# A change to a kernel

A Trainium2 kernel in raw Bass. Each change is traced through the code before it is run; then its result is given, and at the end why.

## The inputs

From the reference program:

~~~python
D_MODEL = 1024
BATCH = 1
SEQ = 512
DEPTH = 2
N_MIXERS = 2
SSM_GROUP = 16
SSM_GROUPS = D_MODEL // SSM_GROUP
SSM_STATE = 64
DT_MIN = 1e-3
DT_MAX = 1e-1
SSM_C_STD = 0.5
SB_HEADS = 16
SB_HEAD_DIM = D_MODEL // SB_HEADS
Q_BLOCK = 128
FFN_HIDDEN = -(-8 * D_MODEL // (3 * 256)) * 256
DEEPNORM_ALPHA = (2 * DEPTH) ** 0.25
DEEPNORM_BETA = (8 * DEPTH) ** -0.25
LN_EPS = 1e-5
N_SSM_LAYERS = (DEPTH + 1) // 2
N_SB_LAYERS = DEPTH // 2
A_GROUPS = 8
A_GROUP_DIM = 64
A_WIDTH = A_GROUPS * A_GROUP_DIM
A_CHUNK = 128
B_HEADS = 8
B_HEAD_DIM = 64
B_WIDTH = B_HEADS * B_HEAD_DIM
B_BRANCHES = ((128, 1), (512, 4), (2048, 16))
B_BLOCK = 128
C_HEADS = 4
C_DK = 128
C_DV = 256
C_GATE_RANK = 16
C_TAU = 16.0
C_CHUNK = 64
D_FF = 2816
CONV_W = 3
EPS = 1e-6
NEG = -1e30
N_EVEN = (DEPTH + 1) // 2
N_ODD = DEPTH // 2
EVEN_IN = 2 * A_WIDTH + 3 * B_WIDTH
ODD_IN = 2 * C_HEADS * C_DK + 2 * C_HEADS * C_DV + C_GATE_RANK
_drawn_inputs = setup_inputs
def setup_inputs(seed=0):
    out = dict(first_inputs(seed))
    for name, value in second_inputs(seed + 1).items():
        if name != "x":
            out[name + "_2"] = value
    return out
def setup_inputs(seed=0):
    import zlib
    import numpy as np
    out = dict(_drawn_inputs(seed))
    spreads = {}
    factors = {'ssm_a_re': 8.0,
     'ev_a_ln_g_2': 3.069,
     'ev_a_ln_b_2': 8.0,
     'ev_q_g_2': 8.0,
     'ev_k_g_2': 8.0,
     'ffn_conv_b_2': 6.837}
    for name, (base, spread) in spreads.items():
        noise = np.random.default_rng([zlib.crc32(name.encode()), seed]).standard_normal(out[name].shape)
        drawn = base * np.exp(spread * noise) if base else spread * noise
        out[name] = __import__('jax').numpy.asarray(drawn.astype(out[name].dtype))
    for name, factor in factors.items():
        out[name] = (out[name] * factor).astype(out[name].dtype)
    return out
~~~

## The kernel

This version passes the check below. Parts that the changes do not touch are left out, as marked.

~~~python
import math
from contextlib import ExitStack
import concourse.bass as bass
from concourse import mybir
ALU = mybir.AluOpType
ACT = mybir.ActivationFunctionType
AX = mybir.AxisListType
F32 = mybir.dt.float32
F32R = mybir.dt.float32r
I32 = mybir.dt.int32
P = 128
SEQ = 512
D = 1024
DC = D // P
# ... lines 15 to 35 left out
GLA_HEADS, GLA_CHUNK, GLA_DV, GATE_RANK = 4, 64, 256, 16
GLA_CHUNKS = SEQ // GLA_CHUNK
GLA_TAU = 16.0
TAPS = 3
# ... lines 40 to 69 left out
def build_blocks(nc, t, out):
    ST = plan_stages()
    run = list(ST)
    with ExitStack() as ctx:
        top = [nc.sbuf_base]
        arena_size = (nc.sbuf_usable_end - nc.sbuf_base) // 64 * 64 - 64
        ctx.enter_context(nc.sbuf_tensor("arena", [P, arena_size // 4], F32))
        arena0 = (top[0] + 31) // 32 * 32
        top[0] = arena0
        def at(name, shape, offset, dtype=F32):
            return nc.alloc_sbuf_tensor_at(name, shape, dtype, offset=offset)
        def new(name, shape, dtype=F32):
            words = 1
            for n in shape[1:]:
                words *= n
            here = top[0]
            top[0] = here + (words * 4 + 31) // 32 * 32
            assert top[0] <= arena0 + arena_size, (name, top[0])
            return at(name, shape, here, dtype), here
        def sem(name):
# ... lines 90 to 95 stand in the diff
        xhi, xhi_at = new("x_hi", [P, DC, SEQ], F32R)
        xlo, _ = new("x_lo", [P, DC, SEQ], F32R)
        res, res_at = new("residual", [P, DC, SEQ])
        hhi, hid_at = new("hidden_hi", [P, FC, SEQ], F32R)
        hlo, _ = new("hidden_lo", [P, FC, SEQ], F32R)
        tmp_a, tmp_at = new("tmp_a", [P, 2, SEQ])
        tmp_b, _ = new("tmp_b", [P, 2, SEQ])
        tmp_c, _ = new("tmp_c", [P, 2, SEQ])
        sq, _ = new("squares", [P, 2, SEQ])
        ident, _ = new("ident", [P, P])
        ones_mean, _ = new("ones_mean", [P, P])
        ones, _ = new("ones", [P, P])
        eps_ln, _ = new("eps_ln", [P, 1])
        eps_rms, _ = new("eps_rms", [P, 1])
        one_col, _ = new("one_col", [P, 1])
        pool_pad, _ = new("pool_pad", [P, 1])
        marks, _ = new("marks", [P, 16])
        NROW = 12 * DC
        CROW = (TAPS + 1) * FC
        SROW = 8
        prm, _ = new("params", [P, NROW + 2 * CROW + SROW])
        def tap(layer, k, m):
            return prm[:, bass.ds(m + (NROW + layer * CROW + k * FC), 1)]
        small0 = NROW + 2 * CROW
        gate_bias = prm[:, small0:small0 + GLA_HEADS]
        head_gain = prm[:, small0 + 4:small0 + 6]
        q_gain, k_gain = prm[:, small0 + 6:small0 + 7], prm[:, small0 + 7:small0 + 8]
# ... lines 123 to 129 stand in the diff
        small_st = at("small_rows", [SROW, P], wst_at + 12 * KB + 1536)
        xnat = at("x_natural", [P, TAU, 512], hid_at + 72 * KB)
        w_re = at("cl_re", [P, PAIRS, LAGS, GH], hid_at)
        w_im = at("cl_im_neg", [P, PAIRS, LAGS, GH], hid_at + 18 * KB)
        toe = at("toeplitz", [P, GROUPS, P], hid_at + 36 * KB)
        v_tmp = at("v_tmp", [P, 2, 4, TAU, GH], hid_at + 68 * KB)
        uu = at("u_chunks", [P, GROUPS, NCH], res_at)
        vt = [at("bl_rows0", [P, 2, 4, P], wst_at), at("bl_rows1", [P, 2, 4, P], tmp_at + 8 * KB)]
        v_buf = at("bl_piece", [P, 2, 2, 4, TAU * GH], tmp_at)
        k_rows = at("k_rows", [P, 16, P], tmp_at + 8 * KB)
        w_tmp = at("w_tmp", [P, 4, LAGS, GH], tmp_at + 13 * KB + 512)
        b_st = at("b_stage", [PAIRS, 2, 2 * GP * GH], whi_at)
        c_st = at("c_stage", [P, 2, 8, 2, GP], whi_at + 16 * KB)
        states = at("states", [P, NCH + 1, 2, PAIRS], whi_at)
        seg_pow = at("segment_powers", [P, 2, SEGS, 2, PAIRS], hid_at + 68 * KB)
        s_tmp = at("state_tmp", [P, SEGS * (SEGS - 1) // 2 * 2 * PAIRS], tmp_at)
        a_st = at("a_stage", [PAIRS, 3, 2 * GP], whi_at + 24 * KB)
        dt_st = at("dt_stage", [PAIRS, 2], whi_at + 26 * KB - 512)
        sp_ = at("ssm_scalars", [P, 24, PAIRS], whi_at + 26 * KB)
# ... lines 149 to 169 left out
        after, _ = new("mask_after", [P, P])
# ... lines 171 to 229 left out
        ld_a, ld_b, ld_c, ld_x, ld_d, ld_prm = (sem(f"ld_{n}") for n in "a b c x d prm".split())
        consts, dve_link, act_link = sem("consts"), sem("dve_link"), sem("act_link")
# ... lines 232 to 241 left out
        x_ready, x_permuted = sem("x_ready"), sem("x_permuted")
        ln_sums, ln_xc, ln_sq, ln_sq_used, ln_n, ln_a, ln_hi = (
            sem(n) for n in "ln_sums ln_xc ln_sq ln_sq_used ln_n ln_a ln_hi".split())
        shift_done, ln_shifted, dev_sq, ln_m2, ln_var = (
            sem(n) for n in "shift_done ln_shifted dev_sq ln_m2 ln_var".split())
# ... lines 247 to 260 left out
        ek_done, gq_done, en_done, gkt_done, last_done, es_done, gks_done, tr_k, kt_copied, at_done, at_ready = (
            sem(n) for n in ("ek_done gq_done en_done gkt_done last_done es_done gks_done tr_k kt_copied at_done at_ready").split())
        kv_done, st_ready, st_link, go_done, go_copied, go_sq, go_ms, go_link, go_hi, go_ready = (
            sem(n) for n in ("kv_done st_ready st_link go_done go_copied go_sq go_ms go_link go_hi go_ready").split())
        conv_a, conv_b, rms_t, tr_out, out_rows = (
            sem(n) for n in "conv_a conv_b rms_t tr_out out_rows".split())
        acc_link = sem("acc_link")
        mask_ones, mask_rounded = sem("mask_ones"), sem("mask_rounded")
        prm_copied, out_done = sem("prm_copied"), sem("out_done")
        block = ctx.enter_context(nc.Block())
        def linker(eng, s):
            count = [0]
            def link(ins):
                count[0] += 1
                ins.then_inc(s, 1)
                eng.wait_ge(s, count[0])
            return link
        norm_stage = {0: "ssm_out", 1: "down0", 2: "w_o", 3: "down1", 5: "ev_out", 6: "cdown0", 7: "od_out"}
        def chunk_done(n, c):
            return ST[norm_stage[n]].evac0 + c + 1
# ... lines 281 to 287 stand in the diff
            if name == "glu":
                return wcols(t["ssm_w_glu"][0], i * 256 + (first * 256 + (1 - half) * D))
            if name in ("ssm_out", "w_o", "ev_out", "od_out"):
                w = {"ssm_out": "ssm_w_out", "w_o": "sb_w_o", "ev_out": "ev_w_out_2", "od_out": "od_w_out_2"}[name]
                return wcols(t[w][0], i * 512 + half * 256)
            if name in ("gu0", "gu1"):
                return wcols(t["ffn_w_gu"][int(name[-1])], i * 256 + half * FFN)
            if name in ("conv0", "conv1"):
                return wcols(t["ffn_w_up_2" if half else "ffn_w_gate_2"][int(name[-1])], i * 256)
            if name in ("down0", "down1", "cdown0", "cdown1"):
                w = t["ffn_w_down_2" if name[0] == "c" else "ffn_w_down"][int(name[-1])]
                rows = w.rearrange("(k p) n -> p k n", p=P)[:, half * DOWN_K:(half + 1) * DOWN_K]
                return rows[:, :, bass.ds(i * P, P)]
            w, col = {
                "q": ("sb_w_qkv", 0), "k": ("sb_w_qkv", D), "v": ("sb_w_qkv", 2 * D),
                "ev_u": ("ev_w_in_2", 0), "ev_v": ("ev_w_in_2", 512), "ev_qk": ("ev_w_in_2", 1024),
                "ev_vb": ("ev_w_in_2", 2048),
                "od_q": ("od_w_in_2", 0), "od_k": ("od_w_in_2", 512), "od_v": ("od_w_in_2", 1024), "od_r": ("od_w_in_2", 2048),
            }[name]
# ... lines 307 to 317 left out
        def _(sp):
# ... lines 319 to 354 left out
            for name in run:
                st = ST[name]
                first = 1 if st.it0 == 0 else 0
                if first:
                    for half in range(2):
                        sp.dma_start(tile_view(wst, name, half), tile_source(name, 0, half)).then_inc(w_landed[half], 16)
                with sp.Fori(0, st.iters - first) as i:
                    for half in range(2):
                        source = tile_source(name, i, half, first)
                        sp.wait_ge(wlo_done, i * 2 + ((st.it0 + first) * 2 + half - 1))
# ... lines 365 to 370 left out
        def _(pool):
# ... lines 372 to 414 left out
            pool.wait_ge(tr_x, 8)
            pool.wait_ge(tr_u, 8)
            pool.wait_ge(ld_d, 32)
            nc.gpsimd.tensor_tensor(xnat[:, :, :], xnat[:, :, :], d_bc[:, :].unsqueeze(1).to_broadcast([P, TAU, 512]),
                                    ALU.mult).then_inc(xd_ready, 1)
            sum_link = linker(pool, acc_link)
            def split_last(n):
                st = ST[norm_stage[n]]
                pool.wait_ge(whi_done, (st.it0 + st.iters) * 2 + 2)
                sum_link(nc.gpsimd.tensor_tensor(wlo[:, 1, :], wst[:, 1, :], whi[:, 1, :].bitcast(F32), ALU.subtract))
            def deviation_sums(n):
                pool.wait_ge(evac_done, chunk_done(n, 1))
                sum_link(nc.gpsimd.tensor_tensor(acc, res[:, 0, :], res[:, 1, :], ALU.add))
                pool.wait_ge(shift_done, n + 1)
                for c in range(1, DC - 1):
                    if c < 4:
                        pool.wait_ge(ln_shifted, n * DC + c + 1)
                    else:
                        pool.wait_ge(evac_done, chunk_done(n, c))
# ... lines 434 to 443 stand in the diff
                    pool.wait_ge(evac_done, chunk_done(n, c))
                    chunk = res[:, c, :]
                    sum_link(nc.gpsimd.tensor_tensor(acc if c == 0 else acc_sq, chunk, chunk, ALU.mult))
                    if c > 0:
                        sum_link(nc.gpsimd.tensor_tensor(acc, acc, acc_sq, ALU.add))
                split_last(n)
            deviation_sums(0)
            deviation_sums(1)
            pool.wait_ge(consts, 4)
            pool.wait_ge(evac_done, ST["k"].evac1)
            def stage_qk(i, pp):
                p = i * 2 + pp
                nc.gpsimd.tensor_copy(q_pair[:, pp:pp + 1, :], q_f[:, bass.ds(p, 1), :])
                nc.gpsimd.tensor_copy(k_pair[:, pp:pp + 1, :], k_f[:, bass.ds(p, 1), :]).then_inc(qk_staged, 1)
            def stage_v(i, pp):
                nc.gpsimd.tensor_copy(v_pair[:, pp, :, :], v_t[:, :, bass.ds((i * 2 + pp) * P, P)]).then_inc(v_staged, 1)
            for pp in range(2):
                stage_qk(0, pp)
            pool.wait_ge(evac_done, ST["v"].evac1)
# ... lines 463 to 479 left out
            pool.wait_ge(x_ready, 5 * DC)
# ... lines 481 to 502 left out
            for c in range(4):
                nc.gpsimd.tensor_copy(xhi[:, c, :], u_f[:, c, :]).then_inc(gm_hi, 1)
                pool.wait_ge(gm_hi, c + 1)
                nc.gpsimd.tensor_tensor(xlo[:, c, :], u_f[:, c, :], xhi[:, c, :].bitcast(F32), ALU.subtract).then_inc(gm_ready, 1)
# ... lines 507 to 509 left out
            pool.wait_ge(x_ready, 7 * DC)
# ... lines 511 to 518 left out
            nc.gpsimd.tensor_tensor(wga_lo[:, :, :], wga[:, :, :], wga_hi[:, :, :].bitcast(F32), ALU.subtract).then_inc(wga_ready, 1)
            square_sums(7)
        @block.tensor
        def _(pe):
# ... lines 523 to 681 left out
                    for u in range(2):
                        pe.wait_ge(evac_done, i * 2 + (st.evac0 + u - 1))
                        for half in range(2):
                            pe.wait_ge(hid_ready, st.pair0 - (1 - half) * DOWN_K)
                            pe.wait_ge(wlo_done, i * 4 + ((st.it0 + u) * 2 + half + 1))
                            mm = products(bank[u][:, :], name, half, 0, DOWN_K, hhi, hlo, half * DOWN_K, half == 0, half == 1)
                            mm.then_inc(part_done, 1)
                pairs = st.iters // 2
                if shift_of is None:
                    with pe.Fori(0, pairs) as i:
                        units2(i)
                else:
                    with pe.Fori(0, pairs // 2) as i:
                        units2(i)
                    shift(shift_of)
                    with pe.Fori(0, pairs // 2) as i:
                        units2(i + pairs // 2)
            def shift(n):
                pe.wait_ge(acc_link, acc_count(n - 1) + 1)
                nc.tensor.matmul(bank[4], ones[:, :], acc[:, :], start=True, stop=True).then_inc(shift_done, 1)
            def mean_square(n, c, first, last):
                pe.wait_ge(ln_sq, sq_count(n) + c + 1)
                nc.tensor.matmul(bank[5], ones_mean[:, :], sq[:, c % 2, :], start=first, stop=last).then_inc(ln_sq_used, 1)
            def norm(n):
                if n == 4:
                    for c in range(DC):
                        mean_square(n, c, c == 0, c == DC - 1)
                    return
                pe.wait_ge(acc_link, acc_count(n - 1) + 13)
                nc.tensor.matmul(bank[5], ones_mean[:, :], acc[:, :], start=True, stop=False)
                if n > 4:
                    mean_square(n, 0, False, True)
                    return
                pe.wait_ge(evac_done, chunk_done(n, DC - 1))
                nc.tensor.matmul(bank[5], ones_mean[:, :], res[:, DC - 1, :], start=False, stop=True).then_inc(ln_sums, 1)
                nc.tensor.matmul(bank[6], ones_mean[:, :], acc_sq[:, :], start=True, stop=False)
                pe.wait_ge(dev_sq, (n + 1) * DC)
                nc.tensor.matmul(bank[6], ones_mean[:, :], dev_slot[DC - 1], start=False, stop=True).then_inc(ln_sums, 1)
            def token_stage(name, xh, xl):
                st = ST[name]
                pe.wait_ge(evac_done, st.evac0)
                with pe.Fori(0, st.iters) as i:
                    for half in range(2):
                        pe.wait_ge(wlo_done, i * 2 + (st.it0 * 2 + half + 1))
                        wh, wl = tile_view(whi, name, half), tile_view(wlo, name, half)
# ... lines 727 to 735 left out
            def stick_attention():
# ... lines 737 to 790 left out
                def heads4(i, last):
                    for hd in range(4):
                        sums(hd, i * 4 + hd)
                        if not (last and hd >= 2):
# ... lines 795 to 832 left out
            def dilated_attention():
# ... lines 834 to 863 left out
                def heads4(i, last):
                    for hd in range(4):
                        turn(hd, i * 4 + hd)
                        if not (last and hd >= 2):
# ... lines 868 to 874 left out
            def gate_low():
                pe.wait_ge(wga_ready, 1)
                for k in range(DC):
                    nc.tensor.matmul(bank[4], wga_hi[:, k, :], xhi[:, k, :], start=(k == 0), stop=False)
                    nc.tensor.matmul(bank[4], wga_hi[:, k, :], xlo[:, k, :], start=False, stop=False)
                    mm = nc.tensor.matmul(bank[4], wga_lo[:, k, :], xhi[:, k, :], start=False, stop=(k == DC - 1))
# ... lines 881 to 944 left out
            for name in run:
# ... lines 946 to 950 left out
                elif name == "gu0":
                    feature_stage(name, xhi, xlo, lambda k: (x_ready, 1 * DC + k + 1))
# ... lines 953 to 955 left out
                elif name == "q":
                    feature_stage(name, xhi, xlo, lambda k: (x_ready, 2 * DC + k + 1))
                elif name == "k":
                    feature_stage(name, xhi, xlo, lambda k: (x_ready, 2 * DC + k + 1))
                elif name == "v":
                    token_stage(name, xhi, xlo)
# ... lines 962 to 965 left out
                elif name == "gu1":
                    feature_stage(name, xhi, xlo, lambda k: (x_ready, 3 * DC + k + 1))
# ... lines 968 to 971 left out
                elif name == "ev_u":
                    feature_stage(name, xhi, xlo, lambda k: (x_ready, 4 * DC + k + 1))
                elif name == "ev_v":
                    token_stage(name, xhi, xlo)
                    even_tables()
                elif name == "ev_qk":
                    feature_stage(name, xhi, xlo, lambda k: (x_ready, 4 * DC + k + 1))
                    gated_mlp()
                elif name == "ev_vb":
                    pe.wait_ge(qk_ln, 8)
                    pe.wait_ge(gm_copied, 4)
                    token_stage(name, xhi, xlo)
                    dilated_attention()
                elif name == "ev_out":
                    feature_stage(name, xhi, xlo, lambda k: (gm_ready, k + 1) if k < 4 else (b_ready, k - 4 + 2))
                    norm(5)
                elif name in ("conv0", "conv1"):
                    chunks0 = (5 if name == "conv0" else 7) * DC
                    feature_stage(name, xhi, xlo, lambda k: (x_ready, chunks0 + k + 1))
                elif name in ("cdown0", "cdown1"):
# ... lines 992 to 994 left out
                    else:
                        pe.wait_ge(evac_done, ST[name].evac1)
                        for n in range(TT):
                            for c in range(DC):
                                mm = nc.tensor.transpose(bank[2 * n + c // 4][:, (c % 4) * P:(c % 4 + 1) * P],
                                                         res[:, c, n * P:(n + 1) * P], ident[:, :])
                                if c % 4 == 3:
                                    mm.then_inc(tr_out, 1)
                elif name == "od_q":
                    feature_stage(name, xhi, xlo, lambda k: (x_ready, 6 * DC + k + 1))
                    gate_low()
                elif name == "od_k":
                    feature_stage(name, xhi, xlo, lambda k: (x_ready, 6 * DC + k + 1))
                    gate_up()
                elif name == "od_v":
                    pe.wait_ge(la_lin, GLA_HEADS)
                    token_stage(name, xhi, xlo)
                elif name == "od_r":
                    feature_stage(name, xhi, xlo, lambda k: (x_ready, 6 * DC + k + 1))
                    linear_attention()
                elif name == "od_out":
                    feature_stage(name, xhi, xlo, lambda k: (go_ready, k + 1))
                    norm(7)
        @block.scalar
        def _(act):
            act.wait_ge(tr_c, 4)
            for ri in range(2):
                for n in range(8):
                    src = bank[3 + 2 * ri + n // 4][:, (n % 4) * P:(n % 4 + 1) * P].rearrange(
                        "p (j g h) -> p j g h", g=2, h=GH)
                    for gi in range(2):
                        half = slice(gi * 64, gi * 64 + 64)
                        ins = nc.scalar.copy(ct[half, ri, n * 4:(n + 1) * 4, :], src[half, :, gi, :])
                    ins.then_inc(c_copied, 1)
            act.wait_ge(tr_prm, 1)
            nc.scalar.copy(prm[:, :], bank[7][:, 0:small0 + SROW]).then_inc(prm_copied, 1)
# ... lines 1031 to 1033 left out
            for b in range(8):
                act.wait_ge(tr_u, b + 1)
                nc.scalar.copy(uu[:, b * 8:(b + 1) * 8, :],
                               bank[b][:, :].rearrange("p (g c) -> p g c", g=8)).then_inc(u_copied, 1)
            def x_high(f):
                act.wait_ge(tr_x, f + 1)
                nc.scalar.copy(xhi[:, f, :].rearrange("p (c s) -> p s c", s=TAU),
# ... lines 1041 to 1043 left out
            def copy_states(n):
# ... lines 1045 to 1047 left out
                nc.scalar.copy(dst, src).then_inc(s_copied, 1)
            for n in range(8):
                if n >= 2:
                    act.wait_ge(s_in, n - 1)
                for ri in range(2):
                    act.wait_ge(tr_v, 2 * n + ri + 4)
                    nc.scalar.copy(vt[n % 2][:, ri, :, :],
# ... lines 1055 to 1058 left out
            for b in range(4):
# ... lines 1060 to 1062 left out
                nc.scalar.copy(k_rows[:, b * 4:(b + 1) * 4, :],
# ... lines 1064 to 1072 left out
            def split(it, half, wait_parts):
# ... lines 1074 to 1076 left out
                nc.scalar.copy(whi[:, half, :], wst[:, half, :]).then_inc(whi_done, 1)
            def stage_loop(name, body):
                st = ST[name]
                last = name == run[-1]
# ... lines 1081 to 1084 left out
                if st.iters > last:
                    with act.Fori(0, st.iters - last) as i:
                        body(i, split_next(i))
                if last:
# ... lines 1089 to 1091 left out
                def body(i, split_next):
                    split_next(0)
                    for u in range(2):
                        act.wait_ge(part_done, i * 4 + (st.part0 + u + 1))
                        act.wait_ge(evac_done, i * 2 + (st.evac0 + u - 1))
                        nc.scalar.activation(tmp_a[:, u, :], bank[u][:, :], func).then_inc(act_out, 1)
                    split_next(1)
                stage_loop(name, body)
            def split_stage(name):
                def body(i, split_next):
                    split_next(0)
                    split_next(1)
                stage_loop(name, body)
            def split_stage_held(name):
                st = ST[name]
                parts = st.parts // 2
                with act.Fori(0, st.iters - 1) as i:
                    for half in range(2):
                        split(i + (st.it0 + 1), half, i * st.parts + (st.part0 + parts * (half + 1)))
# ... lines 1111 to 1122 stand in the diff
                        g, b = (prm[:, col + c:col + c + 1] for col in affine)
                        if n < 3:
                            nc.scalar.activation(xhi[:, c, :], res[:, c, :], ACT.Identity, bias=b, scale=g).then_inc(ln_hi, 1)
                        nc.scalar.activation(res[:, c, :], res[:, c, :], ACT.Identity, bias=b, scale=g).then_inc(ln_a, 1)
                    if n == 3 and c > 0:
                        act.wait_ge(ln_a, n * DC + c)
                        if c > 2:
                            act.wait_ge(ln_sq_used, c - 2)
                        nc.scalar.activation(sq[:, (c - 1) % 2, :], res[:, c - 1, :], ACT.Square).then_inc(ln_sq, 1)
            def rms_norm(n):
                if n > 4:
                    m = sq_count(n)
                    act.wait_ge(evac_done, chunk_done(n, DC - 1))
                    act.wait_ge(ln_sq_used, m)
                    nc.scalar.activation(sq[:, 0, :], res[:, DC - 1, :], ACT.Square).then_inc(ln_sq, 1)
# ... lines 1138 to 1144 stand in the diff
                    if n > 4 and c == 2:
                        st = ST[norm_stage[n]]
                        split(st.it0 + st.iters, 1, st.part1)
            def stick_attention():
                def weigh(hd, h, part):
                    act.wait_ge(lw_done, h * 2 + (part + 2))
                    w = keep[:, hd % 2, STICK_PARTS[part]]
                    nc.scalar.activation(w, w, ACT.Exp).then_inc(w_done, 1)
                def soft(hd, h, first=False):
                    act.wait_ge(z_done, h + 1)
                    z = psum[:, 0:3, :].rearrange("p b n -> p (b n)")[:, 0:STICK]
                    if not first:
                        act.wait_ge(sp_done, h * 4 - 3)
                    nc.scalar.activation(lnp[:, :], z, ACT.Abs).then_inc(soft_link, 1)
                    act.wait_ge(soft_link, h * 2 + 1)
                    nc.scalar.activation(lnp[:, :], lnp[:, :], ACT.Exp, scale=-1.0).then_inc(soft_link, 1)
                    if not first:
                        act.wait_ge(o_done, h)
                    nc.scalar.copy(keep[:, hd % 2, :], z).then_inc(z_copied, 1)
                    if not first:
                        weigh((hd + 3) % 4, h - 1, 0)
                    act.wait_ge(soft_link, h * 2 + 2)
                    nc.scalar.activation(lnp[:, :], lnp[:, :], ACT.Ln, bias=one_col[:, 0:1]).then_inc(ln_part, 1)
                def heads4(i, last):
                    for hd in range(4):
                        if last and hd == 3:
# ... lines 1171 to 1174 left out
                soft(0, 0, first=True)
# ... lines 1176 to 1198 left out
            def conv_stage(name):
                st = ST[name]
                layer = int(name[-1])
                def body(i, split_next):
                    split_next(0)
                    for u in range(2):
                        act.wait_ge(part_done, i * 4 + (st.part0 + u + 1))
                        act.wait_ge(evac_done, i * 2 + (st.evac0 + u - 1))
                        nc.scalar.activation(tmp_a[:, u, :], bank[u], ACT.Identity, bias=tap(layer, TAPS, i * 2 + u),
                                             scale=tap(layer, TAPS - 1, i * 2 + u)).then_inc(conv_a, 1)
# ... lines 1209 to 1213 left out
            def even_tables():
                for n in range(2):
                    act.wait_ge(ws_tr, n + 1)
                    nc.scalar.copy(ws_t[:, 4 * n:4 * n + 4, :], bank[5 + n].rearrange("p (g s) -> p g s", g=4)).then_inc(ws_copied, 1)
                act.wait_ge(gv_var, 1)
                nc.scalar.activation(gv_rs, gv_mv[:, :, 1], ACT.Ln, bias=eps_rms[:, 0:1]).then_inc(gv_link, 1)
                act.wait_ge(gv_link, 1)
                nc.scalar.activation(gv_rs, gv_rs, ACT.Exp, scale=-0.5).then_inc(gv_rstd, 1)
            def head_norms():
                act.wait_ge(evac_done, ST["ev_qk"].evac1)
                for c in range(12):
                    if c >= 4:
                        act.wait_ge(qk_ms, c - 3)
                    if c < 8:
                        nc.scalar.activation(sq_even[:, c % 4, :], qk_f[:, c, :], ACT.Square).then_inc(qk_sq, 1)
                    if c >= 4:
                        nc.scalar.activation(qk_rs[:, c - 4, :], bank[c % 4], ACT.Ln,
                                             bias=eps_rms[:, 0:1]).then_inc(qk_ln, 1)
                act.wait_ge(qk_ln, 8)
                nc.scalar.activation(qk_rs[:, :, :], qk_rs[:, :, :], ACT.Exp, scale=-0.5).then_inc(qk_rstd, 1)
            def dilated_attention():
                def expo(hd, h):
                    for n in range(TT):
                        act.wait_ge(mx_done, h * 4 + (n + 1))
                        row = prob[:, hd % 2, ROW_AT[n]:ROW_AT[n] + (n + 1) * P]
                        nc.scalar.activation(row, row, ACT.Exp, bias=neg_max[:, hd % 2, n:n + 1],
                                             accum_out=den[:, hd % 2, n:n + 1]).then_inc(pexp, 1)
                def normalise(hd, h):
                    act.wait_ge(den_done, h + 1)
                    for n in range(TT):
                        row = prob[:, hd % 2, ROW_AT[n]:ROW_AT[n] + (n + 1) * P]
                        nc.scalar.activation(row, row, ACT.Copy, scale=rden[:, hd % 2, n:n + 1]).then_inc(pn_done, 1)
                def copy_turned(h):
                    act.wait_ge(tr_p, h + 1)
                    act.wait_ge(pv_done, h + 1)
                    nc.scalar.copy(prob_t[:, :], psum[:, 4:7, :].rearrange("p b n -> p (b n)")[:, 0:STICK]).then_inc(pt_copied, 1)
                def heads4(i, last):
                    for hd in range(4):
                        copy_turned(i * 4 + hd)
                        if not (last and hd == 3):
                            normalise((hd + 1) % 4, i * 4 + (hd + 1))
                        if not (last and hd >= 2):
# ... lines 1256 to 1262 left out
            def log_decay():
                for h in range(GLA_HEADS):
                    act.wait_ge(la_done, h + 1)
                    nc.scalar.activation(la[:, h, :], bank[4 + h], ACT.Identity, bias=gate_bias[:, h:h + 1]).then_inc(la_lin, 1)
# ... lines 1267 to 1269 left out
                nc.scalar.activation(ge[:, :, :], ge[:, :, :], ACT.Exp, scale=-1.0).then_inc(la_link, 1)
                act.wait_ge(la_link, 2)
                nc.scalar.activation(ge[:, :, :], ge[:, :, :], ACT.Ln, bias=one_col[:, 0:1]).then_inc(ln_a1, 1)
            def decays():
                act.wait_ge(cum_done, GLA_HEADS)
                nc.scalar.activation(ge[:, :, :], cum[:, :, :], ACT.Exp, scale=1.0 / GLA_TAU).then_inc(ek_done, 1)
                nc.scalar.activation(gkt[:, :, :], cum[:, :, :], ACT.Exp, scale=-1.0 / GLA_TAU).then_inc(en_done, 1)
                act.wait_ge(last_done, 1)
                nc.scalar.activation(gks[:, :, :], gks[:, :, :], ACT.Exp, scale=1.0 / GLA_TAU).then_inc(es_done, 1)
            def linear_attention():
                for n in range(TT):
                    act.wait_ge(tr_k, n + 1)
                    nc.scalar.copy(gks_t[:, n, :, :], bank[n].rearrange("p (h d) -> p h d", h=GLA_HEADS)).then_inc(kt_copied, 1)
                def rstd_head(h):
# ... lines 1284 to 1286 left out
                    nc.scalar.activation(o_rs[:, h % 2, :], bank[4 + 2 * (h % 2)], ACT.Ln, bias=eps_rms[:, 0:1],
                                         scale=1.0 / GLA_DV).then_inc(go_link, 1)
                    act.wait_ge(go_link, 2 * h + 1)
                    nc.scalar.activation(o_rs[:, h % 2, :], o_rs[:, h % 2, :], ACT.Exp, scale=-0.5).then_inc(go_link, 1)
                for h in range(GLA_HEADS):
                    for dv in range(2):
                        m = 2 * h + dv
                        act.wait_ge(go_done, m + 1)
                        nc.scalar.copy(go[:, m, :], bank[4 + m % 4]).then_inc(go_copied, 1)
                    for dv in range(2):
# ... lines 1297 to 1300 left out
                        nc.scalar.activation(sq_odd[:, dv, :], go[:, m, :], ACT.Square).then_inc(go_sq, 1)
# ... lines 1302 to 1313 left out
            for name in run:
# ... lines 1315 to 1355 left out
                elif name == "od_q":
                    split_stage(name)
                    act.wait_ge(ga_done, 1)
                    nc.scalar.copy(ga_t[:, :], bank[4]).then_inc(ga_copied, 1)
# ... lines 1360 to 1375 left out
                elif name in ("cdown0", "cdown1"):
# ... lines 1377 to 1380 left out
                    else:
                        split_stage(name)
                        for n in range(2 * TT):
# ... lines 1384 to 1386 left out
                            nc.scalar.copy(out_t[:, n // 2, 512:1024], bank[n]).then_inc(go_link, 1)
# ... lines 1388 to 1397 left out
        def _(dve):
            link = linker(dve, dve_link)
            V = nc.vector
            V.memset(ones_mean[:, :], 1.0 / D)
            V.memset(ones[:, :], 1.0)
            V.memset(eps_ln[:, :], LN_EPS)
            V.memset(eps_rms[:, :], RMS_EPS)
# ... lines 1405 to 1464 left out
            def cmul(o, a, b, tmp):
# ... lines 1466 to 1469 left out
                tt(o[0], o[0], tmp[0], ALU.subtract)
# ... lines 1471 to 1494 left out
            tt(s(14), s(14), s(15), ALU.subtract)
# ... lines 1496 to 1500 left out
            for f in range(DC):
                dve.wait_ge(xhi_done, f + 1)
                V.tensor_tensor(xlo[:, f, :].rearrange("p (c s) -> p s c", s=TAU),
                                bank[f][:, :].rearrange("p (s c) -> p s c", s=TAU),
                                xhi[:, f, :].bitcast(F32).rearrange("p (c s) -> p s c", s=TAU),
                                ALU.subtract).then_inc(x_ready, 1)
            shape = [P, 4, TAU, GH]
            with dve.Fori(0, 4) as i:
                for buf in range(2):
# ... lines 1510 to 1521 left out
                    V.tensor_tensor(o[0], o[0], v_tmp[:, 0], ALU.subtract)
# ... lines 1523 to 1559 left out
            def put_gelu(n):
# ... lines 1561 to 1564 left out
                V.tensor_tensor(hlo[:, f, :], y_gelu[:, n % 4, :], hhi[:, f, :].bitcast(F32), ALU.subtract).then_inc(hid_ready, 1)
# ... lines 1566 to 1569 left out
            def split(it, half):
                dve.wait_ge(whi_done, it * 2 + half + 1)
                V.tensor_tensor(wlo[:, half, :], wst[:, half, :], whi[:, half, :].bitcast(F32),
                                ALU.subtract).then_inc(wlo_done, 1)
# ... lines 1574 to 1578 left out
            def stage_loop(name, body):
                st = ST[name]
                last = name == run[-1]
                def split_next(i):
                    return lambda half: split(i + (st.it0 + 1), half)
                if st.iters > last:
                    with dve.Fori(0, st.iters - last) as i:
                        body(i, split_next(i))
                if last:
                    body(st.iters - 1, lambda half: None)
            def put_hidden(src, m, count):
                V.tensor_copy(hhi[:, bass.ds(m, 1), :], src).then_inc(zhi_done, 1)
                dve.wait_ge(zhi_done, count)
                V.tensor_tensor(hlo[:, bass.ds(m, 1), :], src, hhi[:, bass.ds(m, 1), :].bitcast(F32),
                                ALU.subtract).then_inc(hid_ready, 1)
            def gate_stage(name, m0):
                st = ST[name]
                def body(i, split_next):
                    split_next(0)
                    for u in range(2):
                        dve.wait_ge(part_done, i * 4 + (st.part0 + u + 3))
                        dve.wait_ge(act_out, i * 2 + (st.pair0 - DC + u + 1))
                        V.tensor_tensor(tmp_b[:, u, :], bank[2 + u][:, :], tmp_a[:, u, :], ALU.mult).then_inc(evac_done, 1)
                        dve.wait_ge(evac_done, i * 2 + (st.evac0 + u + 1))
                        put_hidden(tmp_b[:, u:u + 1, :], i * 2 + (m0 + u), i * 2 + (st.pair0 + u + 1))
                    split_next(1)
                stage_loop(name, body)
            def residual(bank_, m, n):
                here = res[:, bass.ds(m, 1), :]
# ... lines 1608 to 1611 left out
            def square(n, c):
# ... lines 1613 to 1616 left out
                if c == DC - 1:
                    dve.wait_ge(acc_link, acc_count(n - 1) + 3)
                V.tensor_tensor(dev_slot[c], res[:, c, :], res[:, c, :], ALU.mult).then_inc(dev_sq, 1)
            def shift(n):
                dve.wait_ge(shift_done, n + 1)
                dve.wait_ge(evac_done, chunk_done(n, 3))
                for c in range(DC):
                    V.scalar_tensor_tensor(res[:, c, :], bank[4], -1.0 / (2 * P * (1.0 if c < 4 else ALPHA)), res[:, c, :],
# ... lines 1625 to 1627 left out
            def out_stage(name, n):
                st = ST[name]
                if n < 4:
                    for c in range(DC):
                        link(V.tensor_tensor(res[:, c, :], xhi[:, c, :].bitcast(F32), xlo[:, c, :].bitcast(F32), ALU.add))
# ... lines 1633 to 1652 left out
                        square(n, i + u)
                    if ahead:
                        split(i + (st.it0 + u + 1), 1)
                looped = st.iters // 2 if n is not None and n < 4 else st.iters - 2
                with dve.Fori(0, looped // 2) as i:
                    for u in range(2):
                        unit(i * 2, u, True)
                if n is not None and n < 4:
                    shift(n)
                    for c in range(looped, DC):
                        unit(c - c % 2, c % 2, c < DC - 1, True)
                elif n is not None:
                    for u in range(2):
                        unit(looped, u, u == 0)
                else:
                    unit(looped, 0, True)
                    dve.wait_ge(part_done, st.part1)
                    residual(bank[1], DC - 1, n)
            def pass_split(n):
# ... lines 1672 to 1701 stand in the diff
                    for half in range(2):
                        for u in range(2):
                            n = 2 * half + u
                            dve.wait_ge(part_done, i * 4 + (st.part0 + n + 1))
                            V.tensor_scalar(dst[:, bass.ds(i * 4 + n, 1), :], bank[n].unsqueeze(1), scale, 0.0,
                                            ALU.mult, ALU.add).then_inc(evac_done, 1)
                        split_next(half)
                stage_loop(name, body)
            def token_stage(name, dst, hold=False):
                st = ST[name]
                def body(i, split_next):
                    for half in range(2):
                        for n in range(TT):
                            dve.wait_ge(part_done, i * 8 + (st.part0 + 4 * half + n + 1))
                            V.tensor_copy(dst[:, n, bass.ds(i * 512 + half * 256, 256)],
                                          bank[4 * half + n][:, 0:256]).then_inc(evac_done, 1)
                        if not (hold and half):
                            split_next(half)
                stage_loop(name, body)
            def stick_attention():
# ... lines 1722 to 1734 left out
                def log_weights(hd, h):
                    for part in range(2):
                        dve.wait_ge(cs_done, h * 2 + (part + 1))
                        w = keep[:, hd % 2, STICK_PARTS[part]]
                        V.tensor_tensor(w, w, cs[:, STICK_PARTS[part]], ALU.subtract).then_inc(lw_done, 1)
                def put_pair(p):
                    dve.wait_ge(o_done, p * 2 + 3)
                    V.tensor_copy(hhi[:, bass.ds(p, 1), :], bank[7].unsqueeze(1)).then_inc(o_hi, 1)
                    dve.wait_ge(o_hi, p + 1)
                    V.tensor_tensor(hlo[:, bass.ds(p, 1), :], bank[7].unsqueeze(1), hhi[:, bass.ds(p, 1), :].bitcast(F32),
                                    ALU.subtract).then_inc(o_ready, 1)
                def heads4(i, last):
                    for hd in range(4):
                        log_weights(hd, i * 4 + hd)
                        if not (last and hd == 3):
                            soft((hd + 1) % 4, i * 4 + (hd + 1))
                        if hd % 2 == 1:
                            put_pair(i * 2 + hd // 2)
                soft(0, 0)
                with dve.Fori(0, HEADS // 4 - 1) as i:
                    heads4(i, False)
                heads4(HEADS // 4 - 1, True)
            def rms(n, gcol):
                dve.wait_ge(act_link, 2 * n + 2)
                first = (n - 4) * DC
                for c in range(DC + 1):
# ... lines 1761 to 1767 stand in the diff
                    if c >= 1:
                        m = c - 1
                        dve.wait_ge(ln_hi, 3 * DC + first + m + 1)
                        V.tensor_tensor(xlo[:, m, :], tmp_c[:, m % 2, :], xhi[:, m, :].bitcast(F32), ALU.subtract).then_inc(x_ready, 1)
            def split_stage(name):
                def body(i, split_next):
                    split_next(0)
                    split_next(1)
                stage_loop(name, body)
            def conv_stage(name):
                st = ST[name]
                layer = int(name[-1])
                n0 = (st.evac1 - st.evac0) * layer
                def body(i, split_next):
                    split_next(0)
                    for u in range(2):
                        dve.wait_ge(conv_a, i * 2 + (n0 + u + 1))
                        V.scalar_tensor_tensor(tmp_a[:, u, 1:SEQ], bank[u][:, 0:SEQ - 1], tap(layer, 1, i * 2 + u),
                                               tmp_a[:, u, 1:SEQ], ALU.mult, ALU.add).then_inc(step_link, 1)
# ... lines 1787 to 1789 left out
                    for u in range(2):
                        dve.wait_ge(part_done, i * 4 + (st.part0 + u + 3))
                        dve.wait_ge(act_out, i * 2 + (st.pair0 - DC + u + 1))
                        V.tensor_tensor(tmp_b[:, u, :], bank[2 + u], tmp_a[:, u, :], ALU.mult).then_inc(evac_done, 1)
                        dve.wait_ge(evac_done, i * 2 + (st.evac0 + u + 1))
                        put_hidden(tmp_b[:, u:u + 1, :], i * 2 + u, i * 2 + (st.pair0 + u + 1))
                    split_next(1)
                stage_loop(name, body)
            def put_x(src, m, hi_sem, ready, count):
                V.tensor_copy(xhi[:, bass.ds(m, 1), :], src).then_inc(hi_sem, 1)
                dve.wait_ge(hi_sem, count)
                V.tensor_tensor(xlo[:, bass.ds(m, 1), :], src, xhi[:, bass.ds(m, 1), :].bitcast(F32),
                                ALU.subtract).then_inc(ready, 1)
            link = linker(dve, ev_link)
            def gate_norm():
# ... lines 1805 to 1810 left out
                for n in range(TT):
                    V.tensor_scalar(gv_t[:, n, :], gv_t[:, n, :], gv_mv[:, n, 0:1], gv_rs[:, n:n + 1],
                                    ALU.subtract, ALU.mult).then_inc(gv_scaled, 1)
# ... lines 1814 to 1838 left out
            def dilated_attention(values):
# ... lines 1840 to 1860 left out
                def heads4(i, first, last):
                    for hd in range(4):
                        if not (last and hd == 3):
                            sums((hd + 1) % 4, i * 4 + (hd + 1))
                        if hd == 0 and not first:
# ... lines 1866 to 1868 left out
                        if not (last and hd >= 2):
                            rows((hd + 2) % 4, i * 4 + (hd + 2))
                        if hd % 2 == 1 and not last:
# ... lines 1872 to 1883 left out
            def cumulate():
# ... lines 1885 to 1889 left out
                V.scalar_tensor_tensor(la[:, :, :].rearrange(flat), la[:, :, :].rearrange(flat), 0.0, ge[:, :, :].rearrange(flat),
                                       ALU.min, ALU.subtract).then_inc(st_link, 1)
# ... lines 1892 to 1896 left out
                V.tensor_tensor(gks[:, :, :].rearrange("p h (n s) -> p (h n) s", s=GLA_CHUNK),
                                c4[:, :, GLA_CHUNK - 1:GLA_CHUNK].to_broadcast([P, GLA_HEADS * GLA_CHUNKS, GLA_CHUNK]), c4,
                                ALU.subtract).then_inc(last_done, 1)
# ... lines 1900 to 2030 left out
~~~

## The check

Each version is built for the chip and then run in the instruction-level simulator with its race detector on. The run must end, and the outputs must be finite and agree with the reference within bounds. A version can fail by a data race, a semaphore race, a deadlock, NaN or inf, wrong values, a read of memory that it has not written, or a refusal by the build. The simulator fills memory that was never written with NaN and refuses most reads of bytes that still belong to an earlier tile. The race detector takes semaphore waits and drains, with what follows from them, as order. Queue order serves between TensorE's matmuls and transposes, except in the row-tile case below; on another engine it does not order a compute instruction's write after an earlier compute instruction's read, whatever the distance. It also counts as data races, when nothing orders them, two engines on one PSUM bank and 32-partition quadrant, reads included; two matmuls from different row tiles of one tiling mode into one bank and quadrant; and two Pool instructions in which different Q7 cores both read or both write the same 16 partitions, the cores being counted from each operand's start partition. A wait on an engine's compute instruction covers its earlier compute instructions. Most reads of SBUF or PSUM bytes last written under another tensor's name are refused, padding included.

## Change 1, to the kernel above

~~~diff
--- before.py
+++ after.py
@@ -90,6 +90,7 @@
             return ctx.enter_context(nc.semaphore(name))
         psum = ctx.enter_context(nc.psum_tensor("psum", [P, 8, 512], F32))
         bank = [psum[:, i, :] for i in range(8)]
+        mean, rstd_all = bank[5], bank[6]
         wst, wst_at = new("w_stage", [P, 2, TILE])
         whi, whi_at = new("w_hi", [P, 2, TILE], F32R)
         wlo, _ = new("w_lo", [P, 2, TILE], F32R)
@@ -123,7 +124,7 @@
         rstd = sq[:, 0, :]
         acc, acc_sq = tmp_a[:, 0, :], tmp_a[:, 1, :]
         dev_slot = [acc_sq, tmp_b[:, 0, :], tmp_b[:, 1, :], tmp_c[:, 0, :], tmp_c[:, 1, :], sq[:, 0, :], sq[:, 1, :], tmp_b[:, 0, :]]
-        mean, mean_sq, variance, rstd_ln = acc, tmp_c[:, 0, :], tmp_c[:, 1, :], tmp_b[:, 1, :]
+        mean_sq, variance, rstd_ln = tmp_c[:, 0, :], tmp_c[:, 1, :], tmp_b[:, 1, :]
         d_bc, _ = new("d_rows", [P, 512])
         prm_st = at("param_rows", [NROW, P], wst_at + 12 * KB)
         conv_st = at("conv_rows", [CROW, 2, P], wst_at + 12 * KB + 512)
@@ -281,7 +282,7 @@
         def sq_count(n):
             return 0 if n <= 4 else DC + n - 5
         def acc_count(n):
-            return 18 * min(n + 1, 4) + 14 * max(n - 4, 0)
+            return 14 * (min(n + 1, 4) + max(n - 4, 0))
         def wcols(w, col, n=256):
             return w.rearrange("(k p) n -> p k n", p=P)[:, :, bass.ds(col, n)]
         def tile_source(name, i, half, first=0):
@@ -434,10 +435,6 @@
                     sum_link(nc.gpsimd.tensor_tensor(acc, res[:, 0, :] if c == 1 else acc, res[:, c, :], ALU.add))
                     pool.wait_ge(dev_sq, n * DC + c + 1)
                     sum_link(nc.gpsimd.tensor_tensor(acc_sq, acc_sq, dev_slot[c], ALU.add))
-                pool.wait_ge(ln_m2, 2 * n + 2)
-                pool.wait_ge(dev_sq, (n + 1) * DC)
-                for c in range(4, DC):
-                    sum_link(nc.gpsimd.tensor_tensor(res[:, c, :], res[:, c, :], mean, ALU.subtract))
                 split_last(n)
             def square_sums(n):
                 for c in range(DC - 1):
@@ -1111,12 +1108,11 @@
                 split(st.it0 + st.iters, 0, st.part1 - parts)
             def layer_norm(n, affine):
                 act.wait_ge(ln_sums, 2 * n + 1)
-                nc.scalar.activation(mean_sq, bank[5], ACT.Square).then_inc(ln_m2, 1)
-                nc.scalar.copy(mean, bank[5]).then_inc(ln_m2, 1)
+                nc.scalar.activation(mean_sq, mean, ACT.Square).then_inc(ln_m2, 1)
                 act.wait_ge(ln_var, n + 1)
                 nc.scalar.activation(rstd_ln, variance, ACT.Ln, bias=eps_ln[:, 0:1]).then_inc(act_link, 1)
                 act.wait_ge(act_link, 2 * n + 1)
-                nc.scalar.activation(rstd_ln, rstd_ln, ACT.Exp, scale=-0.5).then_inc(act_link, 1)
+                nc.scalar.activation(rstd_all, rstd_ln, ACT.Exp, scale=-0.5).then_inc(act_link, 1)
                 for c in range(DC + 1):
                     if c < DC:
                         act.wait_ge(ln_n, n * DC + c + 1)
@@ -1138,7 +1134,7 @@
                 act.wait_ge(ln_sq_used, sq_count(n + 1))
                 nc.scalar.activation(rstd, bank[5], ACT.Ln, bias=eps_rms[:, 0:1]).then_inc(act_link, 1)
                 act.wait_ge(act_link, 2 * n + 1)
-                nc.scalar.activation(rstd, rstd, ACT.Exp, scale=-0.5).then_inc(act_link, 1)
+                nc.scalar.activation(rstd_all, rstd, ACT.Exp, scale=-0.5).then_inc(act_link, 1)
                 for c in range(DC):
                     act.wait_ge(rms_t, (n - 4) * DC + c + 1)
                     nc.scalar.copy(xhi[:, c, :], tmp_c[:, c % 2, :]).then_inc(ln_hi, 1)
@@ -1672,30 +1668,27 @@
                 dve.wait_ge(acc_link, acc_count(n))
                 V.memset(marks[:, 15:16], 0.0).then_inc(wlo_done, 1)
             def norm(n):
-                dve.wait_ge(ln_m2, 2 * n + 1)
+                dve.wait_ge(ln_m2, n + 1)
                 dve.wait_ge(ln_sums, 2 * n + 2)
                 V.tensor_tensor(variance, bank[6], mean_sq, ALU.subtract).then_inc(ln_var, 1)
-                dve.wait_ge(ln_m2, 2 * n + 2)
                 def centre(c):
                     V.tensor_tensor(res[:, c, :], res[:, c, :], mean, ALU.subtract).then_inc(ln_xc, 1)
+                def low(m):
+                    dve.wait_ge(ln_a, n * DC + m + 1)
+                    V.tensor_tensor(xlo[:, m, :], res[:, m, :], xhi[:, m, :].bitcast(F32), ALU.subtract).then_inc(x_ready, 1)
                 centre(0)
                 centre(1)
                 dve.wait_ge(act_link, 2 * n + 2)
-                for c in range(DC + 2):
-                    if c < DC:
-                        if c < 4:
-                            dve.wait_ge(ln_xc, n * 4 + c + 1)
-                        else:
-                            dve.wait_ge(acc_link, acc_count(n) - 1 - DC + c + 1)
-                        V.tensor_tensor(res[:, c, :], res[:, c, :], rstd_ln, ALU.mult).then_inc(ln_n, 1)
-                        if c < 2:
-                            centre(c + 2)
-                        if c == DC - 1:
-                            pass_split(n)
-                    if n < 3 and c >= 2:
-                        m = c - 2
-                        dve.wait_ge(ln_a, n * DC + m + 1)
-                        V.tensor_tensor(xlo[:, m, :], res[:, m, :], xhi[:, m, :].bitcast(F32), ALU.subtract).then_inc(x_ready, 1)
+                for c in range(DC):
+                    dve.wait_ge(ln_xc, n * DC + c + 1)
+                    V.tensor_tensor(res[:, c, :], res[:, c, :], rstd_all, ALU.mult).then_inc(ln_n, 1)
+                    if n < 3 and c > 0:
+                        low(c - 1)
+                    if c + 2 < DC:
+                        centre(c + 2)
+                pass_split(n)
+                if n < 3:
+                    low(DC - 1)
             def copy_stage(name, dst, scale):
                 st = ST[name]
                 def body(i, split_next):
@@ -1761,7 +1754,7 @@
                     if 2 <= c < DC:
                         dve.wait_ge(x_ready, n * DC + c - 1)
                     if c < DC:
-                        V.scalar_tensor_tensor(tmp_c[:, c % 2, :], res[:, c, :], prm[:, gcol + c:gcol + c + 1], rstd,
+                        V.scalar_tensor_tensor(tmp_c[:, c % 2, :], res[:, c, :], prm[:, gcol + c:gcol + c + 1], rstd_all,
                                                ALU.mult, ALU.mult).then_inc(rms_t, 1)
                         if n > 4 and c == DC - 1:
                             pass_split(n)
~~~

### Trace

1. Hunks in order.
- Names: `mean, rstd_all = bank[5], bank[6]`, both PSUM.
- The SBUF `mean` (`acc`, which is `tmp_a[:, 0]`) is dropped.
- `acc_count` becomes 14 per norm.
- Pool: four subtractions and two waits (`ln_m2`, `dev_sq`) are removed from `deviation_sums`.
- ACT `layer_norm`: the copy of bank 5 is removed, leaving one `ln_m2` increment per norm. The Exp writes bank 6.
- ACT `rms_norm`: the Exp writes bank 6 from `rstd` in `sq[:, 0]`.
- DVE `norm`: all eight `centre` calls run on DVE reading bank 5, the multiply reads bank 6, `ln_xc` rises 8 per norm, and `pass_split` moves.
- DVE `rms`: in1 becomes bank 6.

2. Counts of `acc_link`. `deviation_sums` gives 1 for the first add, then c = 1..6 with two each, 12, so 13. `split_last` adds one: 14. `square_sums` gives 1 + 6*2 = 13, plus 1: 14. `acc_count(-1)` = 0, `acc_count(0)` = 14, `acc_count(3)` = 56, `acc_count(4)` = 56, `acc_count(5)` = 70. PE waits for `acc_count(n - 1) + 13`, which is the last sum, and `pass_split` waits for `acc_count(n)`, the split. These agree.

3. Counts of `ln_xc`. DVE runs centre(0), centre(1), then centre(c+2) for c = 0..5: eight per norm. The wait `n * DC + c + 1` at n=0, c=0 is 1; at n=3, c=7 it is 32, the last centre. `ln_m2` is one per norm against `n + 1`. Both match.

4. Operand rules. `centre` and the multiply each have one SBUF and one PSUM tensor input. `scalar_tensor_tensor` in `rms` has res in SBUF, prm as pointer scalar, and bank 6 as the other tensor. The Trainium skill's PSUM page allows VectorE at most one tensor input from PSUM, which holds here. ACT writes fp32 to bank 6, a 4-byte dtype. Legal.

5. Removed Pool waits. Does the next Pool work still have cover? `split_last` writes only `wlo[:, 1]` and waits on `whi_done`. The next `deviation_sums` writes `acc` after `evac_done` for a later stage, whose DVE evacuations come after this norm. For `acc_sq`, the PE read of it precedes `ln_sums` 2n+2, which DVE waits for before `ln_var`. No loss is found in the printed lines.

6. Bank 6 inside one layer norm. DVE reads bank 6 for `variance` and increments `ln_var`; ACT waits `ln_var >= n + 1`, then Ln to SBUF, then Exp to bank 6, second `act_link`. DVE multiplies after `act_link >= 2n + 2`. Between these, centre(0) and centre(1) read bank 5 while ACT writes bank 6: different banks. ACT's Square of bank 5 is ended by `ln_m2` before any centre. Ordered.

7. Does `pass_split` form a cycle? At n=0 DVE has done mult(7) and low(6) before it. low(6) needs ACT's chunk 6, which needs `ln_n`, already given. Pool's `split_last` needs `whi_done` from ACT and no DVE result after the sums. The ACT line that splits before `layer_norm` for n<4 is seen in `split_stage`, both halves in each trip, and in lines partly left out; the old code also held DVE there before low(6). No cycle shows.

8. Bank 5 and bank 6 against PE after norms 0 to 2. The next stage is gu0, q or gu1, feature stages on banks 0 to 3. The token stage v, which reaches banks 4 to 7, comes after q, whose matmuls waited for `x_ready` up to 2*DC+8; low(7) of norm(1) follows every centre and multiply. PE's bank 5 write in norm(1) waits for `acc_link` 14+13 = 27, built on `evac_done` increments from DVE after norm(0). Ordered.

9. Norm 3 is different: n == 3 feeds the squares of norm 4. ACT at c=1 waits `ln_n >= 26`, writes res chunk 1, waits `ln_a >= 25`, then `nc.scalar.activation(sq[:, 0, :], res[:, 0, :], ACT.Square).then_inc(ln_sq, 1)`. PE's `norm(4)` runs `mean_square(4, 0, True, False)`: `pe.wait_ge(ln_sq, sq_count(4) + 0 + 1)`, which is `ln_sq >= 1`, then a matmul into `bank[5]` with start=True. Is DVE finished with `mean` there?

10. DVE order at n=3: centre0, centre1, mult0, centre2, mult1, centre3, mult2, centre4, mult3, centre5, mult4, centre6, mult5, centre7, mult6, mult7. `ln_n >= 26` is met by mult1. It covers centre2 at most. centre3 to centre7 read bank 5 later, and PE's first write is held only by `ln_sq >= 1`. Nothing in between names `ln_xc` or `ln_n` above 26.

11. Could PE be forced late? ACT at c=3 does `act.wait_ge(ln_sq_used, 1)` before its third square, so PE's mean squares are meant to run inside ACT's chunk loop, not after it. Middle trip: mean_square c=3 waits `ln_sq >= 4`, from ACT c=4, which needed `ln_n >= 29` (mult4); that covers centre5, but centre6 and centre7 remain. Last: c=7 needs all. So matmuls 0 to 3 at least are unordered with some centre reads.

12. Did the old form have this? There `mean` was an SBUF copy made before `act_link`, so bank 5 was free when the squares began. The PE call site of norm(3) and norm(4) is in left-out lines 968-971, but those are unaltered, and the printed `norm(4)` body holds only the `ln_sq` wait. The conflict is both byte-level (mean overwritten by start=True) and a bank and quadrant collision between TensorE write and VectorE read.

13. RMS norms. For n=4 the ACT Exp writes bank 6 after `ln_sq_used` reaches 8, which follows all norm 3 multiplies. DVE reads bank 6 after `act_link` 10; ev_u waits for all `x_ready` before ev_v reaches bank 6. For n>4, bank 6 is read before any later PE write of it, by the same `x_ready` gate. Ordered.

14. Forecast: the counts hold and no deadlock appears. The fault met first should be PE's `mean_square(4, ...)` write of bank 5 against DVE's `centre` reads in norm(3), a data race. Wrong values could follow from a replaced mean, but the detector would be expected to stop on the race first.

Verdict before the run: it fails with a data race (chance of passing: 4 in 100).

### Result

The version failed with a data race.

~~~text
PsumBankConflict: PSUM bank conflict (core 0): PE WRITE(psum) and the earlier DVE READ(psum) both use PSUM bank 5, partitions 0-31, and nothing orders them: the earlier instruction is DVE instruction #911 and engine PE is only synchronized with DVE instructions through #906.
Prior Instruction I-10512 : DVE TensorTensor out=[dt.float32@residual_54_set+2560:[[4096, 128], [1, 512]]] in=[dt.float32@residual_54_set+2560:[[4096, 128], [1, 512]], dt.float32@psum_set+2560:[[4096, 128], [1, 512]]] op=AluOpType.subtract  update:S[ln_xc]++1
Current Instruction I-4503 :  PE Matmult wait:S[ln_sq]>=1 out=[dt.float32@psum_set+2560:[[4096, 128], [1, 512]]] in=[dt.float32@squares_60_set:[[1024, 128], [1, 512]], dt.float32@ones_mean_62_set:[[128, 128], [1, 128]]] start_tensor_calc=True stop_tensor_calc=False tile_size=(128, 128) tile_position=(0, 0)  update:S[ln_sq_used]++1
~~~

## Trying a fix

Step 10 found it: DVE #911 is `centre(5)` of `norm(3)`, as `residual` offset 2560 is chunk 5, and #906 is mult1, `ln_n` 26. The PE matmult waiting for `ln_sq` 1 is `mean_square(4, 0, True, False)`. PE must wait for every centre, `ln_xc` 32.

~~~diff
--- before.py
+++ after.py
@@ -702,4 +702,5 @@
             def norm(n):
                 if n == 4:
+                    pe.wait_ge(ln_xc, 4 * DC)
                     for c in range(DC):
                         mean_square(n, c, c == 0, c == DC - 1)
~~~

Four norms raise `ln_xc` by 8 each, so 32 comes from the last read of `mean`, and every write of `norm(4)` to bank 5 follows it. ACT may stop at c = 3 for `ln_sq_used`, but DVE's centres and multiplies in norm 3 need only `ln_xc` and the earlier `act_link`, so no cycle arises. What remains is a fault over bank 6 that this one hid, perhaps in left-out lines; the printed gates make that unlikely. Chance of passing: 88 in 100.

The patched version passed the check.

The run confirms that with the added wait the whole kernel passes; the patched version was not run on a chip. The patch cures the fault: the sums of `norm(4)` overwrite `mean` only after its last reader. It gives up the overlap of PE's first mean squares with the later centres, and ACT's third square, which waits for `ln_sq_used` 1, now follows the last centre too. ACT could instead wait for `ln_xc` 32 before its first square; that form was not run.

## Why change 1 failed

The deciding rule comes from the message and the Trainium skill's PSUM page: two engines on one bank and quadrant need an order. In the passing kernel ACT copied bank 5 into SBUF first (`nc.scalar.copy(mean, bank[5])`), and `centre` read the copy.

A chip could be harmed too: where the two accesses overlap in time the PSUM page gives a collision error and wrong reads, and a late `centre` would take a partial sum of the squares as the mean. No chip run was made.

The trace in hindsight. The forecast was right. Steps 9 to 11 decided it, and they hold. Recounted, matmul k waits on mult(k+1), which covers centre(k+2), so matmuls 0 to 4 are exposed; the trace's "matmuls 0 to 3 at least" is within that. Step 7 leaned partly on left-out lines about ACT's splits; the pass of the patched version settles, in the simulator, its doubt about a cycle, and the bank 6 ordering of steps 6 and 13.

To carry over. When an SBUF copy of a PSUM result is replaced by direct reads of the bank, find the accesses that other engines make to the same bank and quadrants, the next TensorE write above all, and check that they are ordered against every such read. A later write needs a wait that covers the last read, not just an early one in an interleaved loop.
